# A change to a kernel

A Trainium2 kernel in raw Bass. Each change is traced through the code before it is run; then its result is given, and at the end why.

## The inputs

From the reference program:

~~~python
D_MODEL = 2048
BATCH = 1
SEQ = 256
DEPTH = 1
MIX_WIDTH = D_MODEL
DIFF_WIDTH = MIX_WIDTH // 2
MLA_WIDTH = MIX_WIDTH - DIFF_WIDTH
DH_DIFF = 64
DV_DIFF = 2 * DH_DIFF
H_DIFF = DIFF_WIDTH // DV_DIFF
QK_NOPE = 128
QK_ROPE = 64
QK_HEAD = QK_NOPE + QK_ROPE
V_MLA = 128
H_MLA = MLA_WIDTH // V_MLA
Q_LORA = 512
KV_LORA = 256
ROPE_THETA = 10000.0
D_FF = ((8 * D_MODEL + 3 * 256 - 1) // (3 * 256)) * 256
REL_BUCKETS = 32
REL_MAX_DIST = 128
Q_BLOCK = 128
EPS = 1e-6
Q_DIFF_COLS = H_DIFF * 2 * DH_DIFF
K_DIFF_COLS = H_DIFF * 2 * DH_DIFF
V_DIFF_COLS = H_DIFF * DV_DIFF
IN_COLS = Q_DIFF_COLS + K_DIFF_COLS + V_DIFF_COLS + Q_LORA + KV_LORA + QK_ROPE
CONV_WIDTH = D_MODEL // 2
CONV_K = 3
HEAD_DIM = 128
ATTN_WIDTH = D_MODEL // 2
N_HEADS = ATTN_WIDTH // HEAD_DIM
D_FF_2 = 4 * D_MODEL
BLOCK_Q = 128
SPLIT_SIZES = (CONV_WIDTH, CONV_WIDTH, CONV_WIDTH,
               ATTN_WIDTH, ATTN_WIDTH, ATTN_WIDTH,
               N_HEADS, D_MODEL, D_MODEL)
def setup_inputs(seed=0):
    out = dict(first_inputs(seed))
    for name, value in second_inputs(seed + 1).items():
        if name != "x":
            out[name + "_2"] = value
    return out
def setup_inputs(seed=0):
    import zlib
    import numpy as np
    out = dict(_drawn_inputs(seed))
    spreads = {}
    factors = {'g_norm1': 8.0,
     'g_q_diff': 8.0,
     'g_k_diff': 8.0,
     'lambda_vecs': 8.0,
     'g_subln': 8.0,
     'g_q_a': 8.0,
     'g_kv_a': 8.0,
     'g_q_mla': 8.0,
     'g_k_mla': 8.0,
     'g_norm2': 6.931,
     'g_mix_2': 3.077,
     'b_gate_2': 8.0,
     'g_mlp_2': 15.387,
     'g_final_2': 7.314,
     'b_f_2': 4.275}
    for name, (base, spread) in spreads.items():
        noise = np.random.default_rng([zlib.crc32(name.encode()), seed]).standard_normal(out[name].shape)
        drawn = base * np.exp(spread * noise) if base else spread * noise
        out[name] = __import__('jax').numpy.asarray(drawn.astype(out[name].dtype))
    for name, factor in factors.items():
        out[name] = (out[name] * factor).astype(out[name].dtype)
    return out
~~~

## The kernel

This version passes the check below. Parts that the changes do not touch are left out, as marked.

~~~python
import concourse.bass as bass
from concourse import mybir
from contextlib import ExitStack, contextmanager
import math
import numpy as np
F32 = mybir.dt.float32
F32R = mybir.dt.float32r
ACT = mybir.ActivationFunctionType
ALU = mybir.AluOpType
AX = mybir.AxisListType
P = 128
S = 256
# ... lines 13 to 15 left out
NW = 512
UC = 2
DU = 2
RAW = 4
SPL = 4
# ... lines 21 to 23 left out
F1 = 5632
# ... lines 25 to 42 left out
    _at = 0
    for _n, _k in _names:
        _rows[_n] = (_at, _k)
        _at += _k
NROW1 = sum(k for _, k in ROWS1.values())
NROW2 = sum(k for _, k in ROWS2.values())
KV_PAIR = (0, 1, 2, 1)
C_ID, C_TRI, C_COS, C_SIN, C_MASK, C_END = 0, 128, 256, 320, 384, 512
SEGMENTS = ((0, 8), (8, 4), (12, 4))
LEAD = 2 * SEGMENTS[0][1]
NPRO = 32
PRO_RING = 4
GAPS = [0] * 12 + [2 * ((i + 1) * 24 // 39 - i * 24 // 39) for i in range(38)] + [0] * 3 + [2]
LAST_OUT = 2 * len(GAPS) - 1
ORDER = "".join("w" + "a" * g for g in GAPS)
assert len(GAPS) == 54 and sum(GAPS) == 80 - NPRO
ORDER += "w" * 8 + ("w" + "wa" * 4 + "w" * 7) * 4 + "w" * 12 * 6 + "w" * 4
ORDER += "w" * (24 + 24 + 16 + 32 + 16 + 16 * 8)
# ... lines 61 to 66 stand in the diff
LOAD_OF = [(g, r) for g, (kind, k0, n) in enumerate(GROUPS) for r in range(n)]
WIDE = len(LOAD_OF)
GT2 = PARTS.index("gt2")
assert WIDE == 80 and sum(n for _, _, n in PROLOGUE) == NPRO
def last_of_group(a):
    return LOAD_OF[a][1] == GROUPS[LOAD_OF[a][0]][2] - 1
def completed(a):
    if a < WIDE:
        return [LOAD_OF[a][0]] if last_of_group(a) else []
    return [len(GROUPS) + (a - WIDE) // 4] if a % 4 == 3 else []
def sums_by(a):
    if a < NPRO:
        return LOAD_OF[a][0] + 1
    return len(PROLOGUE) + ((a - NPRO) // 2 + 1 if a < WIDE else (WIDE - NPRO) // 2 + a + 1 - WIDE)
def sums_of(n_):
    return sums_by(max(a for a in range(WIDE) if LOAD_OF[a][0] == n_) if n_ < len(GROUPS) else
                   WIDE + 4 * (n_ - len(GROUPS)) + 3)
def prologue():
# ... lines 85 to 97 left out
def modulation(u):
    def products(v):
        after = [0, 1] if v == 0 else [v // DU + 1]
        if v == LAST_OUT:
            after = [len(GAPS) - 1]
        elif v % DU or after == [len(GAPS) - 1]:
            after = []
        return [NPRO + LOADS_A.index(k) for j in after if v >= 0 and j < len(LOADS_W) - 1
                for k in range(LOADS_W[j] + 1, LOADS_W[j + 1])]
# ... lines 107 to 123 left out
class Ledger:
# ... lines 125 to 128 left out
    def next(self, kind):
        self.n[kind] = self.n.get(kind, 0) + 1
        return self.value(kind, self.n[kind])
    def value(self, kind, n, times=1):
        if self.i is None or not self.per.get(kind, 0):
            return n
        return n + self.i * (times * self.per[kind])
    def landed(self, ld):
        return self.value("load", 16 * (ld // RAW + 1), 16 // RAW)
    @contextmanager
    def turns(self, i, count, per):
        before = dict(self.n)
        self.i, self.per = i, {"load": per.get("split", 0) // DU, **per}
# ... lines 142 to 145 left out
        for k, m in made.items():
            self.n[k] += (count - 1) * m
def build(nc, A, out, scr_bias, scr_x):
    ctx = ExitStack()
    with ctx:
        def sb(name, shape, dt=F32, c=ctx):
            return c.enter_context(nc.sbuf_tensor(name, shape, dt))
        def sem(name):
            return ctx.enter_context(nc.semaphore(name))
        sb("to_line", [P, 96])
        raw = sb("raw", [P, RAW, DU * UC * NW])
        w_hi = sb("w_hi", [P, SPL, UC * NW], F32R)
        w_lo = sb("w_lo", [P, SPL, UC * NW], F32R)
        with ExitStack() as c1:
            xT = sb("xT", [P, DC, S], F32, c1)
            early_mix = sb("early_mix", [P, 2, DU * UC * NW], F32, c1)
# ... lines 162 to 226 left out
        ident = cst[:, C_ID:C_ID + P]
        tri = cst[:, C_TRI:C_TRI + P]
        r_mix, r_mix2, r_mlp = kpe[:, 0, 0:TT], kpe[:, 0, TT:2 * TT], kpe[:, 1, 0:TT]
        cos = cst[:, C_COS:C_COS + 64].rearrange("p (t d) -> p t d", t=TT)
        sin = cst[:, C_SIN:C_SIN + 64].rearrange("p (t d) -> p t d", t=TT)
        cmask = cst[:, C_MASK:C_MASK + P]
        early = [early_mix[:, 0, :], early_mix[:, 1, :], wide[:, 0, :], wide[:, 1, :]]
        qT = x_res[:, 0, :].rearrange("p (h s) -> p h s", h=H)
        kT = x_res[:, 1, :].rearrange("p (h s) -> p h s", h=H)
        biasW = wide[:, :, :].rearrange("p t n -> p (t n)")[:, 0:H * 384]
        biasE = biasW.rearrange("p (h m) -> p h m", h=H)
        grow = v_tok[:, :, :].rearrange("p t n -> p (t n)")
        acc = [ctx.enter_context(nc.psum_tensor(f"acc{i}", [P, TT, NW], F32)) for i in range(3)]
        bank = [ctx.enter_context(nc.psum_tensor(f"bank{i}", [P, NW], F32)) for i in range(2)]
        lgt = acc[2][:, :, :].rearrange("p b (t s) -> p (b t) s", t=2)
        lgt2 = acc[2][:, :, 0:S]
        attT3 = att[:, 2 * S:2 * S + 3 * P]
# ... lines 244 to 249 stand in the diff
        even_used = sem("even_used")
        acc_free = [sem(f"acc_free{i}") for i in range(3)]
        bank_full = [sem(f"bank_full{i}") for i in range(2)]
        bank_free = [sem(f"bank_free{i}") for i in range(2)]
        bank_hi = sem("bank_hi")
        tmp_ready = sem("tmp_ready")
        tmp_used = sem("tmp_used")
        stg_ready = sem("stg_ready")
        act_ready = sem("act_ready")
        sq_ready = sem("sq_ready")
        ss_ready = sem("ss_ready")
        rstd_ready = sem("rstd_ready")
        rstd_used = sem("rstd_used")
        lgt_full = sem("lgt_full")
        lgt_scaled = sem("lgt_scaled")
        nmx_ready = sem("nmx_ready")
        p_ready = sem("p_ready")
# ... lines 267 to 360 left out
        UNITS = DU * len(LOADS_W)
        block = ctx.enter_context(nc.Block())
        odd_bank = {}
        @block.tensor
        def _(pe):
            L = Ledger()
            def wait_bank():
                m = L.n.get("bank", 0)
                L.next("bank")
                b, before = m % 2, m // 2
                if before:
                    pe.wait_ge(bank_free[b], before if L.i is None else before + L.i * (L.per["bank"] // 2))
                return b, before + 1
            def taken(fill):
                pe.wait_ge(bank_free[fill[0]], fill[1])
            def unit(p, act, k0, first, last, width=NW, todo=()):
                u = L.n.get("unit", 0)
                if first:
                    m = L.n.get(("acc", p), 0)
                    L.next(("acc", p))
# ... lines 381 to 386 stand in the diff
                            last_mm = pe.matmul(acc[p][:, t, 0:width], act[x][:, k0 + c, t * P:(t + 1) * P],
                                                w[:, u % SPL, c * NW:c * NW + width],
                                                start=first and c == 0 and s == 0,
                                                stop=last and c == UC - 1 and s == 2)
                last_mm.then_inc(unit_used, 1)
                run(todo)
                modulate()
            opened = [0, 0]
            def part_sums(a):
                if a < NPRO:
                    src = early[a % PRO_RING]
                    pe.wait_ge(early_in[a % PRO_RING], 16 * (a // PRO_RING + 1))
                else:
                    ld = LOADS_A[a - NPRO]
                    src = raw[:, ld % RAW, :]
                    pe.wait_ge(raw_in[ld % RAW], L.landed(ld))
                g, r = LOAD_OF[a]
                n_ = GROUPS[g][2]
# ... lines 405 to 413 left out
                for j in range(4):
                    ins = pe.matmul(dst[32 * j:32 * j + 32, :], ccol[:, 2 * r + j // 2 if n_ == 8 else 4 * r + j, :],
                                    src[:, j * NW:(j + 1) * NW], start=begins, stop=ends)
# ... lines 417 to 420 left out
            def part_columns(n_):
                wide_ = n_ < len(GROUPS) and GROUPS[n_][2] == 8
                pe.wait_ge(part_ready, L.value("groups", sums_of(n_), 4))
# ... lines 424 to 432 left out
            def part_row(n_):
                pe.wait_ge(part_ready, L.value("groups", sums_of(n_), 4))
# ... lines 435 to 480 left out
            def loop(count, per, body):
                with pe.Fori(0, count) as i:
                    with L.turns(i, count, per):
                        body(i)
# ... lines 485 to 604 left out
            for w in range(24, 28):
# ... lines 606 to 612 left out
                pe.wait_ge(lo_ready, u0 + 2)
                L.next("unit")
                for c in range(2):
                    for t in range(TT):
                        for s, (x, wt) in enumerate(((0, w_hi), (0, w_lo), (1, w_hi))):
                            ins = pe.matmul(acc[pair][:, t, :], MIXT[x][:, 12 + c, t * P:(t + 1) * P],
                                            wt[:, (u0 + c) % SPL, p * NW:(p + 1) * NW], start=c == 0 and s == 0,
# ... lines 620 to 636 left out
            def group_by_halves(p, act, k0, n):
# ... lines 638 to 640 left out
                for t in range(TT):
                    for j in range(n):
                        if t == 0:
                            pe.wait_ge(lo_ready, L.next("unit"))
                        for c in range(UC):
                            for s, (x, w) in enumerate(((0, w_hi), (0, w_lo), (1, w_hi))):
                                ins = pe.matmul(acc[p][:, t, :], act[x][:, k0 + UC * j + c, t * P:(t + 1) * P],
                                                w[:, (u0 + j) % SPL, c * NW:(c + 1) * NW],
# ... lines 649 to 663 left out
            def down(extra, at=None, k0=0):
                for g in range(4):
                    if g == 0:
                        extra()
                    group(g % 2, MIXT, 4, k0=k0, at=at(g) if at else None)
# ... lines 669 to 683 left out
            def ffn1(i):
                taken_ = split_taken()
                group(0, ACTT, DC)
                group(1, ACTT, DC)
                down(taken_)
                pe.wait_ge(stg_ready, L.next("stg"))
                turn_stage()
            turn_ = {"unit": 24, ("acc", 0): 3, ("acc", 1): 3, "stg": 1}
            loop(4, {**turn_, "bank": 4, "groups": 1, "load": 16}, ffn1)
            loop(F1 // NW - 6, {**turn_, "bank": 2}, ffn1)
# ... lines 694 to 699 left out
            down(taken_, at=lambda g: {1: last_hidden} if g == 1 else None)
            down(split_taken(), at=lambda g: {1: lambda: x_group(4 + g)} if g else None, k0=4)
            L.n["act"] = F1 // NW
            ready = normed_ready()
            def halfT(k, what):
                src = (sq, stg)[what]
# ... lines 706 to 710 left out
                turn(lambda j: src[:, (j % 2) * NW + (k + j // 2) * P:(j % 2) * NW + (k + j // 2 + 1) * P], 4)
# ... lines 712 to 795 left out
            loop(2, {"unit": 16, ("acc", 0): 1, ("acc", 1): 1},
# ... lines 797 to 813 left out
            def squared_ready():
                pe.wait_ge(tmp_used, L.value("tmp", L.n["tmp"]))
            def ffn2(i):
                group(2, ACTT, DC)
                down(squared_ready)
# ... lines 819 to 821 left out
            loop(F2 // NW - 2, {"unit": 16, ("acc", 0): 2, ("acc", 1): 2, ("acc", 2): 1, "bank": 2, "act": 1,
# ... lines 823 to 827 left out
            down(squared_ready, at=lambda g: {1: last_squared} if g == 1 else None)
            L.n["tmp"] += 2
            squared_ready()
            for g in range(3):
                group(g % 2, MIXT, 4, k0=4)
            group_by_halves(1, MIXT, 4, 2)
        @block.sync
        def _(sp):
            n = [0]
            def load(view, i=None, per=0, width=NW, kind="w"):
                k = n[0]
                assert ORDER[k] == kind
                if i is not None:
                    assert ORDER[k - RAW:k + 1] == ORDER[k - RAW + per:k + 1 + per]
                before = ORDER[:max(k - RAW + 1, 0)]
                if before:
                    count = before.count(before[-1])
                    each = 1 if before[-1] == "a" else DU
                    step = each * ORDER[k:k + per].count(before[-1])
# ... lines 847 to 852 stand in the diff
                        sem_, m = even_used, count // 2 + 1
                    else:
                        sem_, m = bank_full[odd_bank[a][0]], odd_bank[a][1]
                    sp.wait_ge(sem_, m if i is None or not step else i * step + m)
                kc = view.shape[1]
                dst = raw[:, k % RAW, :].rearrange("p (k n) -> p k n", k=kc)[:, :, 0:width]
                sp.dma_start(dst, view).then_inc(raw_in[k % RAW], 16)
                n[0] += 1
                if kind == "w":
                    for _ in range(2):
                        if asked[0] < NPRO:
                            early_ada()
                    while ORDER[n[0]:n[0] + 1] == "a":
                        ada(i, per)
            asked = [0]
            def columns_of(a):
                kind, k0, n_ = GROUPS[LOAD_OF[a][0]]
                r, col, high = LOAD_OF[a][1], kind * D + k0 * P, DC // n_ * P
                return A["w_ada"][r * high:(r + 1) * high, col:col + n_ * P].rearrange("(k p) n -> p k n", p=P), n_ * P
            def early_ada():
                a = asked[0]
                asked[0] += 1
                if a >= PRO_RING:
                    used = a - PRO_RING
                    if used < LEAD:
                        sp.wait_ge(ada_used, used + 1)
                    elif last_of_group(used):
                        sp.wait_ge(part_ready, sums_by(used))
                    else:
                        sp.wait_ge(ada_used, used + 1 - (LOAD_OF[used][0] - 2))
                view, width = columns_of(a)
                sp.dma_start(early[a % PRO_RING].rearrange("p (k n) -> p k n", n=width), view) \
# ... lines 885 to 897 left out
            def loop(count, per, body):
                start = n[0]
                with sp.Fori(0, count) as i:
                    body(i)
                assert n[0] - start == per and per % RAW == 0
                n[0] += (count - 1) * per
            def pairs(w, row, rows_):
# ... lines 905 to 908 left out
                loop(D // (2 * NW), per, body)
            sp.dma_start(cst[:, :], A["consts"][:, 0:C_END]).then_inc(cst_in, 16)
            for name, src in (("c", A["c"][0, :]), ("g1", A["g_norm1"][0, :]), ("g2", A["g_norm2"][0, :])):
                at_, k = ROWS1[name]
                sp.dma_start(rows[at_:at_ + k, 0, :], src.rearrange("(k p) -> k p", p=P)).then_inc(rows_in, 16)
# ... lines 914 to 919 left out
                group(A["w_in"], 0, D, g * NW)
            group(A["w_in"], 0, D, LAT)
            group(A["w_in"], 0, D, LAT + NW, width=KV_LORA + ROPE)
            for g in range(4):
                group(A["w_q_b"], 0, Q_LORA, g * 2 * QKH, width=2 * QKH)
            for g in range(2):
                load(A["w_kv_b"][:, g * 2 * NW:(g + 1) * 2 * NW].rearrange("(k p) n -> p k n", p=P), width=2 * NW)
            for row in (0, D // 2):
                for g in range(4):
                    group(A["w_out"], row, D // 2, g * NW)
            def gate_up(col, i=None, per=0):
                group(A["w_gate"], 0, D, col, i=i, per=per)
                group(A["w_up"], 0, D, col, i=i, per=per)
            def down(w, row, i=None, per=0):
                for g in range(4):
                    load(w[bass.ds(row, 4 * P), g * NW:(g + 1) * NW].rearrange("(k p) n -> p k n", p=P), i, per)
            gate_up(0)
            def ffn1_with_gate2(i):
# ... lines 938 to 947 stand in the diff
            for col in conv_cols:
                group(A["w_in_2"], 0, D, col)
            loop(6, 4, lambda i: group(A["w_in_2"], 0, D, i * NW + 3072, i=i, per=4))
            pairs(A["w_conv_out_2"], 0, D // 2)
            pairs(A["w_attn_out_2"], 0, D // 2)
            def gates(i):
                for g in range(2):
                    if i is None:
                        col, gcol = g * NW, IN2_G + g * NW
                    else:
                        col, gcol = i * (2 * NW) + (2 + g) * NW, i * (2 * NW) + (IN2_G + (2 + g) * NW)
                        sp.wait_ge(gb_used, i * 2 + (1 + g))
                    sp.dma_start(gbias[:, g, :], A["b_gate_2"][0, bass.ds(col, NW)].partition_broadcast(P)) \
                        .then_inc(gb_in[g], 16)
                    group(A["w_in_2"], 0, D, gcol, i=i, per=8)
            sp.wait_ge(attw_ready, 3 * H)
            gates(None)
            loop(3, 8, gates)
            loop(4, 4, lambda i: group(A["w_mix_out_2"], 0, D, i * NW, i=i, per=4))
            group(A["w_ff1_2"], 0, D, 0)
            def ffn2(i):
                group(A["w_ff1_2"], 0, D, i * NW + NW, i=i, per=8)
                down(A["w_ff2_2"], i * NW, i, 8)
            loop(F2 // NW - 1, 8, ffn2)
            down(A["w_ff2_2"], F2 - NW)
            assert n[0] == len(ORDER)
            for t in range(TT):
                for done, n_, g in ((y_scaled, 1, 0), (y_ready, 1, 3), (y_scaled, 2, 1), (y_ready, 2, 2)):
                    sp.wait_ge(done, 2 * t + n_)
                    sp.dma_start(out[0, t * P:(t + 1) * P, g * NW:(g + 1) * NW], x_res[:, t, g * NW:(g + 1) * NW]) \
                        .then_inc(y_out, 16)
            sp.wait_ge(y_out, 16 * 4 * TT)
        @block.scalar
        def _(act):
            L = Ledger()
            def link(ins):
                ins.then_inc(ach, 1)
                act.wait_ge(ach, L.next("ach"))
            def split():
                u = L.n.get("split", 0)
                if u >= UNITS:
                    return
                L.next("split")
                ld = LOADS_W[u // DU]
# ... lines 992 to 999 stand in the diff
                    if s[0] in stages:
                        stages[s[0]](*s[1:])
            def unit(todo=()):
                split()
                L.next("unit")
                run(todo)
                skip_banks(banks_of(L.n["unit"] - 1))
            def units(n, at=None):
                for j in range(n):
                    unit()
                    if at and j in at:
                        at[j]()
            def sum_ready(ago=0):
                act.wait_ge(unit_used, L.value("unit", L.n["unit"] - ago))
            def next_bank():
                m = L.n.get("bank", 0)
                L.next("bank")
# ... lines 1017 to 1021 left out
            def bank_to(dst, n=NW, shape=None, weight=None):
                b = next_bank()
                src = bank[b][:, 0:n]
                if shape:
                    src = src.rearrange("p (k s) -> p k s", k=shape)
                scale = 1.0 if weight is None else cols2[:, ROWS2[weight][0]:ROWS2[weight][0] + 1]
                act.activation(dst, src, ACT.Copy, scale=scale).then_inc(bank_free[b], 1)
            def bank_hi_to(dst, n=NW):
                b = next_bank()
                L.next("bank_hi")
                act.activation(dst, bank[b][:, 0:n], ACT.Copy).then_inc(bank_hi, 1)
# ... lines 1033 to 1036 left out
            def scaled(pair, scale, bias=None, func=None):
                b = next_bank()
                m = L.next("tmp")
                if L.i is not None or m > 2:
                    act.wait_ge(tmp_used, L.value("tmp", L.n["tmp"] - 2))
# ... lines 1042 to 1045 left out
                for c in range(2):
                    k = 2 * pair + c
                    if bias is None:
                        ins = act.activation(tmp[:, half_, c * S:(c + 1) * S], bank[b][:, c * S:(c + 1) * S], ACT.Copy,
                                             scale=scale[:, k:k + 1])
                    else:
                        ins = act.activation(tmp[:, half_, c * S:(c + 1) * S], bank[b][:, c * S:(c + 1) * S],
                                             ACT.Identity, scale=scale[:, k:k + 1], bias=bias[:, k:k + 1])
# ... lines 1054 to 1068 left out
            def square(dst, src):
                act.activation(dst, src, ACT.Square).then_inc(sq_ready, 1)
            def loop(count, per, body):
                with act.Fori(0, count) as i:
                    with L.turns(i, count, per):
                        body(i)
            b_ada = lambda name: A["b_ada"][0, PARTS.index(name) * D:(PARTS.index(name) + 1) * D]
            for name, src in (("gqa", A["g_q_a"][0, :]), ("gkva", A["g_kv_a"][0, :]), ("sh1", b_ada("sh1")),
                              ("sc1", b_ada("sc1")), ("sh2", b_ada("sh2"))):
                at_, k = ROWS1[name]
                act.dma_start(rows[at_:at_ + k, 0, :], src.rearrange("(k p) -> k p", p=P)).then_inc(rows_in, 16)
# ... lines 1080 to 1085 left out
            def modulated(q):
                act.wait_ge(mod_ready, 2 * [k0 <= UC * q < k0 + n_ for k0, n_ in SEGMENTS].index(True) + 2)
                for k in range(UC * q, UC * q + UC):
                    ins = act.activation(xT[:, k, :], xT[:, k, :], ACT.Identity, scale=mcol[:, 1, k:k + 1],
# ... lines 1090 to 1098 left out
            for _ in range(DU):
                split()
            for q in pieces_of(1):
                modulated(q)
            for _ in range(AHEAD - DU):
                split()
# ... lines 1105 to 1112 left out
            def v_out(g, p):
                sum_ready()
                act.activation(v_tok[:, :, (g % 2) * NW:(g % 2 + 1) * NW], acc[p][:, :, :], ACT.Copy) \
                    .then_inc(acc_free[p], 1)
            def v2_out(g, p):
                sum_ready()
                for t in range(TT):
                    ins = act.activation(v_tok[:, t, (g % 2) * NW:(g % 2 + 1) * NW], acc[p][:, t, :], ACT.Copy,
                                         scale=r_mix[:, t:t + 1])
# ... lines 1122 to 1129 left out
            def lat1():
                sum_ready()
                before_sums()
                act.activation(kpe[:, :, :], acc[1][:, :, KV_LORA:KV_LORA + ROPE], ACT.Copy)
# ... lines 1134 to 1148 left out
            def kvb(g):
# ... lines 1150 to 1155 left out
                for t in range(TT):
                    act.activation(v_mla[:, t, 2 * g * P:2 * (g + 1) * P].rearrange("p (h n) -> p h n", h=2),
                                   a[:, t, :, P:2 * P], ACT.Copy)
# ... lines 1159 to 1175 left out
            def dc(h):
                b = next_bank()
                before_sums()
                for t in range(TT):
                    ins = act.activation(sq[:, t * P:(t + 1) * P], bank[b][:, t * P:(t + 1) * P], ACT.Square,
                                         scale=rr[:, t:t + 1], accum_out=ss[:, t:t + 1])
                ins.then_inc(ss_ready, 1)
                act.activation(ostg.rearrange("p t d -> p (t d)"), bank[b][:, 0:TT * P], ACT.Copy) \
                    .then_inc(bank_free[b], 1)
            def haE(h):
                act.wait_ge(nmx_ready, L.next("nmx"))
                for t in range(TT):
                    ins = act.activation(probs[:, t, :], lgt2[:, t, :], ACT.Exp, bias=nmx[:, t:t + 1], scale=SC_M,
# ... lines 1189 to 1206 left out
            for u in range(16):
                unit(window(52 + u) + heads_at(u))
                if u % 4 == 3:
                    p, n_ = (u // 4) % 2, u // 4
                    sum_ready()
                    act.activation(wide[:, :, n_ * NW:(n_ + 1) * NW], acc[p][:, :, :], ACT.Copy) \
# ... lines 1213 to 1239 left out
            def silu_gate(first=False):
                sum_ready()
                if not first:
                    act.wait_ge(stg_ready, L.value("stg", L.n["stg"]))
# ... lines 1244 to 1252 left out
            def ffn1(i):
                units(24, {7: silu_gate})
                L.next("stg")
                hidden_hi()
            turn_ = {"unit": 24, "split": 24, "stg": 1, "bank_hi": 2}
            loop(4, {**turn_, "bank": 4, "load": 16}, ffn1)
            loop(F1 // NW - 6, {**turn_, "bank": 2}, ffn1)
# ... lines 1260 to 1266 left out
            def stage(p, scale, ff=ACT.Copy):
                sum_ready()
                for t in range(TT):
                    ins = act.activation(stg[:, t * NW:(t + 1) * NW], acc[p][:, t, :], ff, scale=scale[:, t:t + 1])
                ins.then_inc(act_ready, 1)
            def conv_in(s):
                if s:
                    act.wait_ge(conv_ready, 2)
                for k in range(2):
                    b = next_bank()
                    act.activation(cc[:, 2 * k:2 * k + 2, 2:S + 2], bank[b][:, :].rearrange("p (k s) -> p k s", k=2),
                                   ACT.Copy).then_inc(bank_free[b], 1)
# ... lines 1279 to 1299 left out
            def forget_hi():
                act.wait_ge(f_in, 16)
                act.activation(f_both[:, :, 0:H], f_raw[:, :, :], ACT.Copy).then_inc(f_hi_ready, 1)
            def forget_exp():
                act.wait_ge(f_abs, 1)
                act.activation(lf[:, 2, :], lf[:, 1, :], ACT.Exp, scale=-1.0).then_inc(f_exp, 1)
# ... lines 1306 to 1315 left out
            def fa(h):
                act.wait_ge(lgt_full, L.next("lgt"))
                act.wait_ge(attw_ready, 2 * H + h)
                for t in range(TT):
                    keys = (t + 1) * P
                    ins = act.activation(probs[:, t, 0:keys], lgt2[:, t, 0:keys], ACT.Identity, scale=SC_F,
# ... lines 1322 to 1332 left out
            for u in range(16):
                unit()
                if u % 4 == 3:
                    p = (u // 4) % 2
                    sum_ready()
                    act.activation(wide[:, :, (u // 4) * NW:(u // 4 + 1) * NW], acc[p][:, :, :], ACT.Copy) \
                        .then_inc(acc_free[p], 1)
                run(heads_at(u, 1))
            for g in range(4):
                units(4, {j: lambda j=j: run(heads_at(16 + j, 1)) for j in range(3)} if g == 0 else None)
                sum_ready()
                act.activation(x_res[:, :, g * NW:(g + 1) * NW], acc[g % 2][:, :, :], ACT.Copy) \
# ... lines 1345 to 1350 left out
            loop(2, {"unit": 16, "split": 16}, gates)
# ... lines 1352 to 1373 left out
            loop(F2 // NW - 2, {"unit": 16, "split": 16, "bank": 2, "tmp": 2}, ffn2)
# ... lines 1375 to 1384 left out
            for t in range(TT):
                r = L.n["rstd"] + t
                act.wait_ge(rstd_ready, r)
                for g in range(2):
                    act.activation(x_res[:, t, g * NW:(g + 1) * NW], x_res[:, t, g * NW:(g + 1) * NW], ACT.Copy,
                                   scale=rstd[:, r % 2, 0:1]).then_inc(y_scaled, 1)
        @block.gpsimd
        def _(pool):
# ... lines 1393 to 1397 left out
            def inv_rms(width, n):
# ... lines 1399 to 1403 left out
                link(pool.tensor_scalar(slot, ss[:, 0:n], 1.0 / width, EPS, ALU.mult, ALU.add))
# ... lines 1405 to 1412 left out
            for name, src in (("sc2", b_ada("sc2")), ("gmix", A["g_mix_2"][0, :]), ("gmlp", A["g_mlp_2"][0, :]),
                              ("convw", A["conv_w_2"][0, :, :].rearrange("j n -> (j n)"))):
                at_, k = ROWS2[name]
                pool.dma_start(rows[at_:at_ + k, 1, :], src.rearrange("(k p) -> k p", p=P)).then_inc(rows2_in, 16)
            at_ = ROWS2["gq"][0]
            for n_, src in enumerate((A["g_q_diff"], A["g_k_diff"])):
                twice = src.unsqueeze(1).broadcast_to([1, 2, 64])
                pool.dma_start(rows[at_ + n_:at_ + n_ + 1, 1, :].rearrange("p (c d) -> p c d", c=2), twice) \
                    .then_inc(rows2_in, 16)
            for n_, src in enumerate((A["g_q_mla"], A["g_k_mla"])):
                pool.dma_start(rows[at_ + 2 + n_:at_ + 3 + n_, 1, :], src[:, 0:NOPE]).then_inc(rows2_in, 16)
            for at_, src in ((0, A["g_subln"]), (128, A["g_q_mla"][:, NOPE:QKH]), (192, A["g_k_mla"][:, NOPE:QKH]),
                             (256, A["lambda_vecs"].rearrange("o a d -> o (a d)"))):
                pool.dma_start(gains_row[:, at_:at_ + src.shape[1]], src).then_inc(gain_in, 16)
            pool.wait_ge(const_set, 3)
            pool.wait_ge(brow_ready, 1)
            pool.dma_start(scr_bias, brow).then_inc(brow_out, 16)
            pool.wait_ge(brow_out, 16)
            inv_rms(D, TT)
            pool.wait_ge(part_ready, len(PROLOGUE))
            pool.dma_start(biasE, bass.AP(scr_bias.tensor, 0, [[1, P], [512, H], [1, 384]])).then_inc(bias_in, 16)
            sizes = {"qk": (64, 16), "lat0": (Q_LORA, 2), "lat1": (KV_LORA, 2), "qb": (QKH, 4), "kvb": (QKH, 4), "dc": (P, 2)}
            for v in range(-24, 52 + 16):
                if v == 50:
                    pool.wait_ge(o_ready, H)
                    pool.dma_start(grow, b_ada("gt1").partition_broadcast(P)).then_inc(gt1_bias, 16)
                for s in window(v):
                    if s[0] in sizes:
                        inv_rms(*sizes[s[0]])
            pool.wait_ge(lgt_full, H)
            pool.wait_ge(o_ready, H)
            pool.dma_start(bf[:, :], A["b_f_2"][0, :].partition_broadcast(P)).then_inc(bf_in, 16)
            pool.dma_start(x_res[:, :, :], A["x"][0, :, :].rearrange("(t p) n -> p t n", p=P)).then_inc(xb_in, 16)
# ... lines 1446 to 1451 stand in the diff
            pool.dma_start(f_raw[:, :, :], A["w_in_2"][:, IN2_F:IN2_F + H].rearrange("(k p) n -> p k n", p=P)) \
                .then_inc(f_in, 16)
            pool.wait_ge(facc_done, 1)
            pool.dma_start(x_res[:, :, :].rearrange("p t n -> p (t n)"), scr_x).then_inc(xb_in, 16)
            inv_rms(D, TT)
            pool.dma_start(grow, A["g_final_2"].partition_broadcast(P)).then_inc(gt_in, 16)
            for _ in range(TT):
                inv_rms(D, 1)
        @block.vector
        def _(dve):
            L = Ledger()
            def link(ins):
                ins.then_inc(dch, 1)
                dve.wait_ge(dch, L.next("dch"))
            def split():
                u = L.n.get("split", 0)
                if u >= UNITS:
# ... lines 1469 to 1474 stand in the diff
            def run(todo):
                for s in todo:
                    if s[0] in stages:
                        stages[s[0]](*s[1:])
            def unit(todo=()):
                split()
                L.next("unit")
                run(todo)
                modulated_here()
            def modulated_here():
                for what, n_ in modulation(L.n["unit"] - 1):
                    {"part": part_sums if n_ < WIDE else part_products, "columns": part_columns, "row": part_row}[what](n_)
            opened = [0, 0]
            def part_products(a):
                ld = LOADS_A[a - NPRO]
                dve.wait_ge(raw_in[ld % RAW], L.landed(ld))
                for c in range(4):
                    k = 4 * (a % 4) + c
                    src = raw[:, ld % RAW, c * NW:(c + 1) * NW]
                    if k == 0:
                        ins = dve.tensor_scalar(part[:, :], src, ccol[:, k, 0:1], None, ALU.mult)
                    else:
                        ins = dve.scalar_tensor_tensor(out=part[:, :], in0=src, scalar=ccol[:, k, 0:1], in1=part[:, :],
                                                       op0=ALU.mult, op1=ALU.add)
# ... lines 1499 to 1501 left out
                dve.wait_ge(part_ready, L.value("groups", sums_by(a), 4))
            def part_sums(a):
# ... lines 1504 to 1512 left out
                else:
# ... lines 1514 to 1517 left out
                    else:
                        ins = dve.tensor_tensor(part[:, :], part[:, :], bank[b][:, :], ALU.add)
                ins.then_inc(part_ready, 1)
                dve.wait_ge(part_ready, sums_by(a))
                if a >= LEAD:
                    dve.sem_inc(bank_free[b], 1)
            def part_columns(n_):
# ... lines 1525 to 1530 left out
                if width == 8:
                    link(dve.tensor_tensor(dst.rearrange("p (h j) -> p h j", h=2),
                                           sums.rearrange("p (j h) -> p h j", h=2),
                                           bias.rearrange("p (h j) -> p h j", h=2), ALU.add))
                else:
                    link(dve.tensor_tensor(dst, sums, bias, ALU.add))
                dve.sem_inc(bank_free[b], 1)
                if name in ("sc1", "sc2"):
                    link(dve.scalar_tensor_tensor(out=dst, in0=dst, scalar=1.0,
                                                  in1=cols1[:, at_(ROWS1["g" + name[2]][0])], op0=ALU.add,
                                                  op1=ALU.mult))
                dve.sem_inc(mod_ready, 1)
            def part_row(n_):
                for j in range(2):
# ... lines 1545 to 1552 left out
                    link(dve.tensor_tensor(dst, sums, dst, ALU.add))
                    dve.sem_inc(bank_free[b], 1)
# ... lines 1555 to 1559 left out
            def sum_ready():
                dve.wait_ge(unit_used, L.value("unit", L.n["unit"]))
            def free(p):
                dve.sem_inc(acc_free[p], 1)
# ... lines 1564 to 1576 left out
            def split_tmp(hi, lo):
                b = next_bank()
                dve.wait_ge(tmp_ready, L.next("tmp"))
                src = tmp[:, (L.n["tmp"] - 1) % 2, :]
                dve.sem_inc(bank_free[b], 1)
                ins = dve.tensor_copy(hi, src)
                link(ins)
                dve.tensor_tensor(lo, src, hi.bitcast(F32), ALU.subtract).then_inc(tmp_used, 1)
# ... lines 1585 to 1591 left out
            def inv_rms_used():
                dve.sem_inc(rstd_used, 1)
            ACTT, MIXT = (actT_hi, actT_lo), (mixT_hi, mixT_lo)
            def x_inv_rms():
                dve.wait_ge(xg_summed, L.n["xg"])
                dve.tensor_reduce(ss[:, 0:TT], ssx[:, :, :], AX.X, ALU.add).then_inc(ss_ready, 1)
                return inv_rms()
            def group_ready():
                L.next("xg")
                dve.sem_inc(xg_ready, 1)
            def diagonal(r):
# ... lines 1603 to 1606 left out
                dve.sem_inc(diag_ready, 1)
# ... lines 1608 to 1614 left out
            def keep_inv_rms(dst, squared=None):
# ... lines 1616 to 1620 left out
                dve.sem_inc(r_kept, 1)
            def rope(x, turns, dst, n, shaped):
# ... lines 1623 to 1634 left out
                return dve.tensor_tensor(o2, a2, b1, ALU.add)
            def loop(count, per, body):
                with dve.Fori(0, count) as i:
                    with L.turns(i, count, per):
                        body(i)
# ... lines 1640 to 1645 left out
            dve.sem_inc(bank_free[b], 1)
            dve.sem_inc(col_ready, 1)
# ... lines 1648 to 1650 left out
            dve.sem_inc(bank_free[b], 1)
            def gain_columns():
# ... lines 1653 to 1655 left out
                dve.sem_inc(bank_free[b], 1)
# ... lines 1657 to 1660 left out
            def second_rows():
                b = next_bank()
                link(dve.tensor_copy(cols2[:, 0:NROW2], bank[b][:, 0:NROW2]))
                dve.sem_inc(bank_free[b], 1)
                lv = lvec.rearrange("p (a b d) -> p a b d", a=2, b=2)
                link(dve.tensor_tensor(lprod, lv[:, :, 0, :], lv[:, :, 1, :], ALU.mult))
                dve.tensor_reduce(lsc[:, 0:2], lprod, AX.X, ALU.add).then_inc(lam_sum, 1)
                link(dve.tensor_scalar(gsub[:, :], gsub[:, :], 1.0 - LAM0, None, ALU.mult))
            def modulated(q):
                dve.wait_ge(h_scaled, q + 1)
                src = xT[:, UC * q:UC * q + UC, :]
                hi = actT_hi[:, UC * q:UC * q + UC, :]
                link(dve.tensor_copy(hi, src))
                dve.tensor_tensor(actT_lo[:, UC * q:UC * q + UC, :], src, hi.bitcast(F32), ALU.subtract) \
# ... lines 1675 to 1681 left out
            for s in prologue():
                if s[0] in todo_of:
                    todo_of[s[0]](*s[1:])
                if s == ("columns", 1):
                    split()
            modulated(0)
            split()
            for q in pieces_of(1)[1:]:
                modulated(q)
            split()
            def head_weight():
                dve.wait_ge(lam_exp, 1)
                link(dve.tensor_tensor(lam[:, :], lsc[:, 3:4], lsc[:, 2:3], ALU.subtract))
                link(dve.tensor_scalar(lam[:, :], lam[:, :], -LAM0, None, ALU.add))
            def qk(g):
                dve.wait_ge(sq_ready, L.next("sq"))
                dve.tensor_reduce(ss[:, 0:16], sq.rearrange("p (a d) -> p a d", d=64), AX.X, ALU.add) \
# ... lines 1699 to 1744 left out
            def kvb(g):
                dve.wait_ge(sq_ready, L.next("sq"))
                dve.tensor_tensor(ss[:, 0:4].rearrange("p (t h) -> p t h", t=TT),
                                  ss[:, 0:4].rearrange("p (t h) -> p t h", t=TT),
                                  sspe[:, :].unsqueeze(2).broadcast_to([P, TT, 2]), ALU.add).then_inc(ss_ready, 1)
# ... lines 1750 to 1763 left out
            def da(h):
# ... lines 1765 to 1770 left out
                for t in range(TT):
                    off = P * (1 - t)
                    ins = dve.scalar_tensor_tensor(out=pr[:, :, t, :], in0=lg[:, :, t, :], scalar=SC_D,
                                                   in1=biasE[:, h, off:off + S].unsqueeze(1).broadcast_to([P, 2, S]),
                                                   op0=ALU.mult, op1=ALU.add)
# ... lines 1776 to 1778 left out
            def daW(h):
# ... lines 1780 to 1783 left out
                for t in range(TT):
                    ins = dve.scalar_tensor_tensor(out=attw[:, t, :], in0=probs[:, 2 + t, :], scalar=rr[:, 2 + t:3 + t],
                                                   in1=probs[:, t, :], op0=ALU.mult, op1=ALU.add)
# ... lines 1787 to 1834 left out
            def gated_to(dst, src, g):
                gate_ = grow[:, g * NW:(g + 1) * NW].unsqueeze(1).broadcast_to([P, TT, NW])
                link(dve.tensor_tensor(dst, src, gate_, ALU.mult))
            def add_first_half(g):
# ... lines 1839 to 1842 left out
                link(dve.tensor_tensor(x_res[:, :, cols], x_res[:, :, cols], wide[:, :, cols], ALU.add))
            for g in range(3):
# ... lines 1845 to 1853 left out
                link(dve.tensor_tensor(x_res[:, :, cols], x_res[:, :, cols], s3, ALU.add))
                group_ready()
            def last_unit():
                split()
                L.next("unit")
            def add_half(t):
                cols = slice(3 * NW, D)
                link(dve.tensor_tensor(s3[:, t, :], acc[1][:, t, :], grow[:, cols], ALU.mult))
                link(dve.tensor_tensor(x_res[:, t, cols], x_res[:, t, cols], s3[:, t, :], ALU.add))
# ... lines 1863 to 1866 left out
            dve.sem_inc(half_ready, 1)
# ... lines 1868 to 1876 left out
            split()
# ... lines 1878 to 1892 left out
            def add_down(dst, g):
                sum_ready()
                link(dve.tensor_tensor(dst[:, :, g * NW:(g + 1) * NW], dst[:, :, g * NW:(g + 1) * NW],
                                       acc[g % 2][:, :, :], ALU.add))
# ... lines 1897 to 1901 left out
            def ffn1(i):
                units(16, {8: gate_taken})
                hidden()
                for g in range(4):
                    units(2)
                    add_down(wide, g)
                hidden_lo()
            turn_ = {"unit": 24, "split": 24, "act": 1, "stg": 1, "bank_hi": 2}
            loop(4, {**turn_, "bank": 4, "load": 16, "groups": 1, "dch": 4 + 2 + 12}, ffn1)
            loop(F1 // NW - 6, {**turn_, "bank": 2, "dch": 4}, ffn1)
            def add_gated(g, src):
                cols = slice(g * NW, (g + 1) * NW)
                for t in range(TT):
                    ins = dve.tensor_tensor(wide[:, t, cols], src[:, t, :], grow[:, cols], ALU.mult)
                link(ins)
                if src is not wide_groups[g]:
                    free(g % 2)
                link(dve.tensor_tensor(x_res[:, :, cols], x_res[:, :, cols], wide[:, :, cols], ALU.add))
# ... lines 1920 to 1934 left out
            dve.sem_inc(gt_used, 1)
# ... lines 1936 to 1945 left out
            def conv(s, k):
                b = next_bank()
                y = tmp[:, 0, :]
                for j in range(3):
                    for c in range(2):
# ... lines 1951 to 1956 left out
                        else:
                            ins = dve.scalar_tensor_tensor(out=yc, in0=u_, scalar=wcol, in1=yc, op0=ALU.mult,
                                                           op1=ALU.add)
                    link(ins)
                link(dve.tensor_tensor(tmp[:, 1, :], y, bank[b][:, :], ALU.mult))
                dve.sem_inc(bank_free[b], 1)
# ... lines 1963 to 1988 left out
            def forget_abs():
                dve.wait_ge(f_full, 2)
                dve.wait_ge(bf_in, 16)
                for t in range(TT):
                    ins = dve.scalar_tensor_tensor(out=lf[:, 0, t * H:(t + 1) * H], in0=acc[2][:, 1, t * H:(t + 1) * H],
                                                   scalar=r_mix[:, t:t + 1], in1=bf[:, :], op0=ALU.mult, op1=ALU.add)
# ... lines 1995 to 1998 left out
            def forget_log():
                dve.wait_ge(f_exp, 1)
                link(dve.tensor_scalar(lf[:, 3, :], lf[:, 2, :], 2.0, None, ALU.add))
# ... lines 2002 to 2005 left out
                for k in range(17, 1, -2):
                    link(dve.scalar_tensor_tensor(out=lf[:, 4, :], in0=lf[:, 4, :], scalar=1.0 / k, in1=lf[:, 3, :],
                                                  op0=ALU.add, op1=ALU.mult))
                link(dve.scalar_tensor_tensor(out=lf[:, 4, :], in0=lf[:, 4, :], scalar=1.0, in1=lf[:, 2, :],
                                              op0=ALU.add, op1=ALU.mult))
# ... lines 2011 to 2013 left out
            def forget_sums():
# ... lines 2015 to 2017 left out
                dve.sem_inc(bank_free[b], 1)
            def forget_T():
# ... lines 2020 to 2023 left out
                dve.sem_inc(bank_free[b], 1)
# ... lines 2025 to 2035 left out
            def fa(h):
                dve.wait_ge(lgt_scaled, h + 1)
                free(2)
                for t in range(TT):
                    ins = dve.tensor_tensor(probs[:, t, t * P:(t + 1) * P], probs[:, t, t * P:(t + 1) * P], cmask, ALU.add)
# ... lines 2041 to 2055 left out
            def gate(p, n_):
                sum_ready()
                dve.wait_ge(gb_in[p], n_)
                for t in range(TT):
                    ins = dve.scalar_tensor_tensor(out=stg[:, t * NW:(t + 1) * NW], in0=acc[p][:, t, :],
                                                   scalar=r_mix[:, t:t + 1], in1=gbias[:, p, :], op0=ALU.mult,
                                                   op1=ALU.add)
                link(ins)
                free(p)
                dve.sem_inc(gb_used, 1)
# ... lines 2066 to 2073 left out
            loop(2, {"unit": 16, "split": 16, "act": 2, "dch": 4}, gates_c)
# ... lines 2075 to 2078 left out
            for g in range(4):
# ... lines 2080 to 2083 left out
                if g == 3:
                    dve.sem_inc(facc_done, 1)
                link(dve.tensor_tensor(wide[:, :, cols], wide[:, :, cols], s3, ALU.add))
                dve.sem_inc(merged_ready, 1)
# ... lines 2088 to 2106 left out
            loop(F2 // NW - 2, {"unit": 16, "split": 16, "act": 1, "dch": 6, "bank": 2, "tmp": 2}, ffn2)
# ... lines 2108 to 2128 left out
            def add_half(t):
                link(dve.tensor_tensor(x_res[:, t, 3 * NW:D], x_res[:, t, 3 * NW:D], acc[1][:, t, :], ALU.add))
                dve.sem_inc(last_half, 1)
            def inv_rms_of_half(t):
                dve.wait_ge(last_squares, t + 1)
                dve.tensor_reduce(ss[:, 0:1], ssx[:, t, :].unsqueeze(1), AX.X, ALU.add).then_inc(ss_ready, 1)
# ... lines 2135 to 2190 left out
MATRICES = ("w_ada", "w_in", "w_q_b", "w_kv_b", "w_out", "w_gate", "w_up", "w_down", "w_in_2", "w_conv_out_2",
            "w_attn_out_2", "w_mix_out_2", "w_ff1_2", "w_ff2_2")
~~~

## The check

Each version is built for the chip and then run in the instruction-level simulator with its race detector on. The run must end, and the outputs must be finite and agree with the reference within bounds. A version can fail by a data race, a semaphore race, a deadlock, NaN or inf, wrong values, a read of memory that it has not written, or a refusal by the build. The simulator fills memory that was never written with NaN and refuses most reads of bytes that still belong to an earlier tile.

## Change 1, to the kernel above

~~~diff
--- before.py
+++ after.py
@@ -61,6 +61,10 @@
 LOADS_W = [k for k, c in enumerate(ORDER) if c == "w"]
 LOADS_A = [k for k, c in enumerate(ORDER) if c == "a"]
 assert len(LOADS_A) == 4 * NADA - NPRO
+SUM_TURNS = F1 // NW - 6
+SUM_FIRST = 54 + 8 + 12 * 4
+def summed_by_dma(j):
+    return SUM_FIRST <= j < SUM_FIRST + 12 * SUM_TURNS and (j - SUM_FIRST) % 12 == 11
 PARTS = ("sh1", "sc1", "gt1", "sh2", "sc2", "gt2")
 PROLOGUE = [(kind, k0, n) for k0, n in SEGMENTS for kind in (0, 1)]
 GROUPS = PROLOGUE + [(kind, 8 * pair, 8) for kind, pair in ((3, 0), (4, 0), (3, 1), (2, 0), (2, 1), (4, 1))]
@@ -244,6 +248,8 @@
         raw_in = [sem(f"raw_in{i}") for i in range(RAW)]
         early_in = [sem(f"early_in{i}") for i in range(PRO_RING)]
         hi_ready = sem("hi_ready")
+        neg_ready = sem("neg_ready")
+        lo_summed = [sem(f"lo_summed{i}") for i in range(DU)]
         lo_ready = sem("lo_ready")
         unit_used = sem("unit_used")
         kv_summed = sem("kv_summed")
@@ -381,6 +387,8 @@
                     if m:
                         pe.wait_ge(acc_free[p], L.value(("acc", p), m))
                 pe.wait_ge(lo_ready, L.next("unit"))
+                if summed_by_dma(u // DU):
+                    pe.wait_ge(lo_summed[u % DU], 16 + L.i * 16)
                 for c in range(UC):
                     for t in range(TT):
                         for s, (x, w) in enumerate(((0, w_hi), (0, w_lo), (1, w_hi))):
@@ -847,6 +855,9 @@
                     a = NPRO + count - 1
                     if before[-1] == "w":
                         sem_, m = lo_ready, DU * count
+                        if summed_by_dma(count - 1):
+                            for s_ in lo_summed:
+                                sp.wait_ge(s_, 16 * ((count - 1 - SUM_FIRST) // 12 + 1))
                     elif a >= WIDE:
                         sem_, m = part_ready, sums_by(a)
                     elif a % 2 == 0:
@@ -938,10 +949,9 @@
                 gate_up(i * NW + NW, i, 16)
                 down(A["w_down"], i * NW, i, 16)
             loop(4, 16, ffn1_with_gate2)
-            def ffn1(i):
-                gate_up(i * NW + 5 * NW, i, 12)
-                down(A["w_down"], i * NW + 4 * NW, i, 12)
-            loop(F1 // NW - 6, 12, ffn1)
+            for i in range(SUM_TURNS):
+                gate_up((i + 5) * NW)
+                down(A["w_down"], (i + 4) * NW)
             gate_up(F1 - NW)
             for block_ in (2, 1):
                 down(A["w_down"], F1 - block_ * NW)
@@ -992,8 +1002,10 @@
                 act.wait_ge(raw_in[ld % RAW], L.landed(ld))
                 if u >= SPL:
                     act.wait_ge(unit_used, L.value("split", u - SPL + 1))
-                act.activation(w_hi[:, u % SPL, :], raw[:, ld % RAW, (u % DU) * 1024:(u % DU + 1) * 1024], ACT.Copy) \
-                    .then_inc(hi_ready, 1)
+                src = raw[:, ld % RAW, (u % DU) * 1024:(u % DU + 1) * 1024]
+                act.activation(w_hi[:, u % SPL, :], src, ACT.Copy).then_inc(hi_ready, 1)
+                if summed_by_dma(u // DU):
+                    act.activation(w_lo[:, u % SPL, :], src, ACT.Copy, scale=-1.0).then_inc(neg_ready, 1)
             stages = {}
             def run(todo):
                 for s in todo:
@@ -1446,6 +1458,13 @@
             inv_rms(D, TT)
             pool.wait_ge(xg_ready, 4)
             pool.dma_start(grow, b_ada("gt2").partition_broadcast(P)).then_inc(gt2_bias, 16)
+            for i in range(SUM_TURNS):
+                for j in range(DU):
+                    u = DU * (SUM_FIRST + 11) + j
+                    ld = LOADS_W[u // DU]
+                    pool.wait_ge(neg_ready, i * DU + (j + 1))
+                    pool.dma_start(w_lo[:, u % SPL, :], raw[:, ld % RAW, j * 1024:(j + 1) * 1024],
+                                   accum_op=ALU.add).then_inc(lo_summed[j], 16)
             inv_rms(D, TT)
             pool.wait_ge(gt_used, 1)
             pool.dma_start(scr_x, x_res[:, :, :].rearrange("p t n -> p (t n)")).then_inc(x_saved, 16)
@@ -1469,6 +1488,9 @@
                     return
                 ld = LOADS_W[u // DU]
                 dve.wait_ge(hi_ready, L.next("split"))
+                if summed_by_dma(u // DU):
+                    dve.sem_inc(lo_ready, 1)
+                    return
                 dve.tensor_tensor(w_lo[:, u % SPL, :], raw[:, ld % RAW, (u % DU) * 1024:(u % DU + 1) * 1024],
                                   w_hi[:, u % SPL, :].bitcast(F32), ALU.subtract).then_inc(lo_ready, 1)
             stages = {}
~~~

### Trace

1. The diff, in order.
 - Constants: `SUM_TURNS` = 11 - 6 = 5, `SUM_FIRST` = 54 + 8 + 48 = 110, and `summed_by_dma(j)`.
 - Semaphores: `neg_ready` and `lo_summed[0..1]` are added.
 - Tensor `unit`: an extra wait on `lo_summed[u % DU]`.
 - Sync `load`: extra waits before a raw slot is reused.
 - Sync ffn1: the hardware loop becomes five Python turns.
 - Scalar `split`: a second activation writes `-src` to `w_lo` and increments `neg_ready`.
 - Gpsimd: ten accumulating DMAs, `raw` into `w_lo`.
 - Vector `split`: for the chosen loads the subtract is replaced by `dve.sem_inc(lo_ready, 1)`.

2. Which loads are chosen? `j - 110` mod 12 must be 11 and j must be in 110..169, so j = 121, 133, 145, 157, 169. Before the tensor engine's second ffn1 loop stand 54 + 8 + 48 = 110 loads, or 220 units. Its body is traced for units 220..243, so load 121 is units 242 and 243, the last two of the turn. Trip i executes load 121 + 12i. After five trips the next load is 170, which the bound excludes. The wait `16 + L.i * 16` gives 16, 32, ..., 80, matching one DMA per turn on each of the two semaphores.

3. Do Scalar and Vector hit the same units despite running ahead? Vector prints three splits before its main units: after `("columns", 1)`, after `modulated(0)`, and after the modulated loop. With that lead the loop body traces splits 223..246, which include 242 and 243. The definition of `AHEAD` is left out; the three splits printed on Vector give the lead used here. Splits 244 to 246 belong to loads 122 and 123 and are not chosen, also on the last trip, where they stand for 170 and 171. The indices agree.

4. Sync without its loop: each turn issues 4 + 4 + 4 = 12 loads, columns `(i + 5) * NW` and rows `(i + 4) * NW`, as the old expressions did for i = 0, 2 and 4. `i is None` makes the wait plain `m`, and `count` now grows with `n[0]`. The last turn ends 60 loads on, as the old `n[0] += (count - 1) * per` did. When load 125 reuses the slot of 121, `count - 1` = 121 and the wait is 16; for 169 it is 16 * (59 // 12 + 1) = 80. Both `lo_summed` semaphores are waited, so the DMAs have finished reading raw. This hunk holds.

5. The accumulating DMA: u = 242 and 243 give `w_lo` slots 2 and 3, and 24 units per turn preserves them modulo 4. Its raw slot is `LOADS_W[121] % RAW`, and 12 loads per turn preserve that. Source and destination are both [128, 1024]. The Trainium skill's DMA page permits accumulate and cast, including into float32r, only from GpSimd, which issues this one. `neg_ready` at 2i + j + 1 comes from the Scalar write of the same slot, whose queue is strict FIFO, and that followed `raw_in`. The sum is raw - rounded raw, the old low part.

6. Could the next turn's DMA fill a wait on `lo_summed`? It needs Scalar's negation for unit 266, which waits until `unit_used` is 263, after tensor unit 243 has passed its `lo_summed` wait. Sync's raw reuse also precedes the raw load that the later negation needs. Two DMAs on one `lo_summed` semaphore are therefore not in flight together. The earlier tensor reads of slots 2 and 3 are covered by `unit_used` before Scalar overwrites them.

7. Could Gpsimd block something? The ten waits stand after the `gt2_bias` DMA and before the `inv_rms(D, TT)` that precedes `gt_used`. Scalar reaches every negation without needing that later norm, and the DMAs need only `neg_ready`. No cycle appears in the printed lines.

8. Now the Vector hunk. Is its increment of `lo_ready` ordered after the previous one? Normal splits use `dve.tensor_tensor(...).then_inc(lo_ready, 1)`, which fires on completion. Chosen splits do `dve.wait_ge(hi_ready, ...)`, then `dve.sem_inc(lo_ready, 1)`. With lead 3, split 241 is in unit 238 and split 242 in unit 239. In `ffn1`, after `units(16, ...)`, these are the two units of g = 1, so no `add_down` lies between them. `modulated_here` adds no instruction in this loop, whose counts contain no "groups". The sequence is: subtract 241 (1024 fp32 per partition), wait `hi_ready` >= 243, increment `lo_ready`.

9. Does `hi_ready` >= 243 prove that subtract 241 finished? It is raised by Scalar's activation of split 242, which waits `unit_used` >= 239, meaning unit 238 done. Unit 238 needs `lo_ready` >= 239 and, as the first unit of g = 1 in `down`, an `acc_free[1]` increment that Vector makes in `hidden()`, before `add_down(wide, 0)`. While Vector is in `add_down(wide, 0)`, splits through 240 are already done, so the tensor engine may finish unit 238 and Scalar may finish splits 241 and 242. Vector then issues subtract 241 and the `hi_ready` wait is already satisfied.

10. The Trainium skill's PSUM page says that semaphore operations are sequencer instructions, that the sequencer waits only for dispatch of prior engine work, and that such an increment is not a completion signal. Thus `lo_ready` can go 241 to 242 through the `sem_inc` while subtract 241 still runs. Tensor unit 241 waits for exactly 242. It may be met by the increment for 242 instead of that of subtract 241, and then `w_lo[:, 1, :]` is read while being written. Sync's `DU * count` = 242 for reusing raw of load 120 can be met in the same way. Every trip repeats this with 24 more. The printed ordinary cases put `link(...)` or a wait before `dve.sem_inc`; here there is none for the subtract.

11. Is the far side also disordered? After split 243, subtract 244 follows in program order and increments on completion, so it cannot overtake the `sem_inc`. The exposed boundary is 241/242.

12. Weighing: indices, slots, DMA counts and raw reuse close. The fault is one counter raised by an asynchronous completion and by an unordered sequencer increment, so the wait for 242 can be met by either. The semaphore ambiguity comes first; the data overlap on `w_lo` slot 1 and on raw is its consequence. The forecast is a semaphore race, with a data race as the nearest alternative.

Verdict before the run: it fails with a semaphore race (chance of passing: 27 in 100).

### Result

The version failed with a semaphore race.

~~~text
SemaphoreRace: DVE (I-13249) increments semaphore 112:lo_ready from 242 to 243 and is not ordered after SP (I-8513)'s wait for it >= 242, which can be met by DVE (I-13245) (incremented it to 242) and also by this update: on hardware the wait may pass after either.
~~~

## Trying a fix

Steps 8 to 10 found this fault. I-13245 is split 241's subtract, raising `lo_ready` to 242; I-13249 is split 242's `dve.sem_inc`, raising it to 243; I-8513 waits to reuse load 120's raw slot. The increment needs a wait for that subtract's completion.

~~~diff
--- before.py
+++ after.py
@@ -1490,4 +1490,5 @@
                 dve.wait_ge(hi_ready, L.next("split"))
                 if summed_by_dma(u // DU):
+                    dve.wait_ge(lo_ready, L.value("split", u))
                     dve.sem_inc(lo_ready, 1)
                     return
~~~

For split 242 the wait is 242 + 24i, which only the completed subtract 241 can supply; for 243 it is 243 + 24i, already supplied by the preceding increment. Every later increment then follows the counted ones. The subtract depends on nothing behind the new wait, so no deadlock is added. The main remaining risk is the accumulating DMA into `w_lo`, whose result or ordering the first fault may have hidden; the waits on `lo_summed` appear to cover it. Chance of passing: 79 in 100.

The patched version passed the check.

The run confirms that the added wait clears the reported race, on the simulator only; the patched version was not run on a chip. It cures the fault and keeps the whole change. It gives up only Vector's freedom to pass a running subtract at the first chosen split of each turn; at the second the wait is already met. The change's DMA and raw-reuse hunks passed together, none tested alone.

## Why change 1 failed

The deciding rule: a wait for a count races when an increment that it did not count could also meet it and is ordered neither after the wait, which the message reports, nor after the increments that the wait counted. The Trainium skill's PSUM page adds that a sequencer-only increment is no completion signal. Before the change the printed Vector `split` raised `lo_ready` only by subtracts on one FIFO engine. The results on a chip could be wrong: SP may reload raw under the running subtract, and the tensor engine may read `w_lo[:, 1, :]` too early.

The trace in hindsight. The forecast was right, and for the true cause; steps 8 to 10 decided it. The message names SP's wait; the tensor engine's wait for 242, which step 10 put first, is not named but has the same gap, and the same added wait closes it. The patched version leaves the DMA waits and the raw reuse of steps 4 to 7 as they were, so those doubts close for this check. Step 3 took its lead from three printed splits with `AHEAD` left out; step 7 leaned on left-out Scalar and Gpsimd lines, and step 8 on Vector's left-out `units`.

To carry over. When a change replaces some of an engine's completion increments with a bare `sem_inc` on the same counter, check that the `sem_inc` is ordered after the completion increments before it on that counter, or after the waits that count them. A wait for the counter's previous value is one way; a wait on another engine's semaphore serves only if the increment that meets it is itself ordered after them.
